# A change to a kernel

A Trainium2 kernel in Tile for eight cores. Each change is traced through the code before it is run; then its result is given, and at the end why.

## The inputs

From the reference program:

~~~python
D_MODEL = 1024
BATCH = 1
SEQ = 512
DEPTH = 1
HEAD_DIM = 64
D_MIX = D_MODEL
D_MOBA = D_MIX // 2
D_RET = D_MIX - D_MOBA
N_HEADS_MOBA = D_MOBA // HEAD_DIM
N_HEADS_RET = D_RET // HEAD_DIM
N_PROJ = 3 * D_MOBA + 4 * D_RET
MOBA_BLOCK = 256
MOBA_TOPK = 3
Q_BLOCK = 128
RET_CHUNK = 256
REL_BUCKETS = 32
REL_MAX_DIST = 128
ROPE_BASE = 10000.0
D_FF = ((8 * D_MODEL // 3 + 255) // 256) * 256
CONV_WIDTH = 3
EPS = 1e-6
NEG = -1e30
kernel_name = 'hybrid_moba_retention_block'
_drawn_inputs = setup_float32
def setup_float32(seed: int = 0) -> dict:
    key = jax.random.key(0)
    ks = jax.random.split(key, 12)
    L = DEPTH
    def nrm(k, shape, scale):
        return jax.random.normal(k, shape, jnp.float32) * scale
    return {
        'x': nrm(ks[0], (BATCH, SEQ, D_MODEL), 1.0),
        'norm_mix_pre': 1.0 + nrm(ks[1], (L, D_MODEL), 0.05),
        'w_in': nrm(ks[2], (L, D_MODEL, N_PROJ), D_MODEL ** -0.5),
        'rel_bias': nrm(ks[3], (REL_BUCKETS, N_HEADS_MOBA), 0.5),
        'w_out': nrm(ks[4], (L, D_MIX, D_MODEL), D_MIX ** -0.5),
        'norm_mix_post': 1.0 + nrm(ks[5], (L, D_MODEL), 0.05),
        'norm_ffn_pre': 1.0 + nrm(ks[6], (L, D_MODEL), 0.05),
        'w_up': nrm(ks[7], (L, D_MODEL, 2 * D_FF), D_MODEL ** -0.5),
        'conv_w': nrm(ks[8], (L, CONV_WIDTH, 2 * D_FF), CONV_WIDTH ** -0.5),
        'conv_b': nrm(ks[9], (L, 2 * D_FF), 0.02),
        'w_down': nrm(ks[10], (L, D_FF, D_MODEL), D_FF ** -0.5),
        'norm_ffn_post': 1.0 + nrm(ks[11], (L, D_MODEL), 0.05),
    }
def setup_float32(seed=0):
    import zlib
    import numpy as np
    out = dict(_drawn_inputs(seed))
    spreads = {}
    factors = {'conv_b': 3.396}
    for name, (base, spread) in spreads.items():
        noise = np.random.default_rng([zlib.crc32(name.encode()), seed]).standard_normal(out[name].shape)
        drawn = base * np.exp(spread * noise) if base else spread * noise
        out[name] = __import__('jax').numpy.asarray(drawn.astype(out[name].dtype))
    for name, factor in factors.items():
        out[name] = (out[name] * factor).astype(out[name].dtype)
    return out
def setup_inputs():
    return {k: jnp.asarray(v).astype(jnp.bfloat16) for k, v in setup_float32(0).items()}
~~~

## The kernel

This version passes the check below.

~~~python
import math
import ml_dtypes
import numpy as np
import concourse.bass as bass
from concourse import mybir
A = mybir.AluOpType
F = mybir.ActivationFunctionType
AX = mybir.AxisListType
BF = mybir.dt.bfloat16
F32 = mybir.dt.float32
E = mybir.EngineType
GROUPS = [list(range(8))]
EPS = 1e-6
MT = (128, 128, 96)
def input_shard_spec():
    return {"rel_bias": (None, ("core_a", "core_b", "hbm"))}
def _consts():
    bf = ml_dtypes.bfloat16
    n = np.arange(512)
    nf = np.maximum(n, 1).astype(np.float32)
    large = 16 + (np.log(nf / np.float32(16)) / np.float32(math.log(8.0)) * np.float32(16)).astype(np.int32)
    bucket = np.where(n < 16, n, np.minimum(large, 31))
    onehot = np.zeros((33, 640), np.float32)
    for u in range(640):
        onehot[bucket[511 - u] if u <= 511 else 32, u] = 1.0
    inv = np.float32(10000.0) ** (-np.arange(0, 64, 2, dtype=np.float32) / np.float32(64))
    ang = np.arange(512, dtype=np.float32)[None, :] * inv[:, None].astype(np.float32)
    cos, sin = np.cos(ang).astype(np.float64), np.sin(ang).astype(np.float64)
    tab = np.zeros((8, 128, 1024))
    for h in range(8):
        lg = math.log(1.0 - 2.0 ** (-5.0 - h))
        qd = np.exp((n - 256) * lg)[None, :]
        kd = np.exp((256 - n) * lg)[None, :] / 8
        tab[h, :, :512] = np.concatenate([cos * qd, cos * qd, cos * kd, cos * kd], 0)
        tab[h, :, 512:] = np.concatenate([sin * qd, sin * qd, sin * kd, sin * kd], 0)
    rot = np.zeros((128, 128), np.float32)
    for b in (0, 64):
        for m in range(32):
            rot[b + m + 32, b + m] = -1.0
            rot[b + m, b + m + 32] = 1.0
    ident = np.eye(128, dtype=np.float32)
    flip = ident[::-1].copy()
    p = np.arange(128)
    mask = (p[None, :] >= p[:, None]).astype(np.float32)
    quad = (p[:, None] % 32 == p[None, :] % 32).astype(np.float32)
    sel = (np.arange(4)[:, None] == p[None, :] // 32).astype(np.float32)
    mats = np.concatenate([ident, flip, rot, mask], 1)
    return mats.astype(bf), onehot.astype(bf), tab.astype(bf), quad, sel.astype(bf)
def kernel(tc, ins, outs):
    nc = tc.nc
    out = outs[0]
    x = ins["x"][0]
    w_in, w_out, w_up, w_down = ins["w_in"][0], ins["w_out"][0], ins["w_up"][0], ins["w_down"][0]
    mats_np, onehot_np, tab_np, quad_np, sel_np = _consts()
    mats_d = nc.inline_tensor(mats_np, name="mats")
    onehot_d = nc.inline_tensor(onehot_np, name="onehot")
    tab_d = nc.inline_tensor(tab_np, name="tabs")
    quad_d = nc.inline_tensor(quad_np, name="quadm")
    sel_d = nc.inline_tensor(sel_np, name="selm")
    r_dram = nc.dram_tensor("r_scratch", [640], BF)
    pid = nc.sync.partition_id()
    pidg = nc.gpsimd.partition_id()
    with tc.sbuf_pool(name="sb", bufs=1) as sb, tc.psum_pool(name="pt", bufs=2) as ppt, tc.psum_pool(name="pm", bufs=6) as ppm:
        def S(shape, dt, name):
            return sb.tile(shape, dt, name=name)
        def MM():
            return ppm.tile([128, 512], F32, name="mm")
        def TP():
            return ppt.tile([128, 1024], BF, name="tp")
        def load(eng, dst, s):
            eng.dma_start(out=dst, in_=s)
        bulk = []
        def bulk_load(dst, s):
            d = nc.sync.dma_start(out=dst, in_=s)
            if len(bulk) >= 3:
                tc.add_manual_dep(d.ins, bulk[-3].ins.name, mybir.DependencyInfo(mybir.DependencyClass.Sync, mybir.DependencyReason.SCHED_ONLY))
            bulk.append(d)
        start = tc.manual_schedule(engines={E.PE, E.Activation, E.DVE, E.SP})
        start.__enter__()
        mats = S([128, 512], BF, "mats")
        nc.scalar.dma_start(out=mats[:], in_=mats_d[:])
        nc.scalar.preload_act_table_set("natural_log_exp_and_others")
        ident, flip, rot, cmask = (mats[:, 128 * i:128 * i + 128] for i in range(4))
        wz = S([128, 512], BF, "wz")
        nc.vector.memset(wz[:], 0.0)
        rb = S([33, 1], BF, "rb")
        nc.vector.memset(rb[:], -1e30)
        eps = S([128, 1], F32, "eps")
        nc.vector.memset(eps[:], EPS)
        oneh = S([33, 640], BF, "oneh")
        nc.gpsimd.dma_start(out=oneh[:], in_=onehot_d[:])
        prow = S([8, 128], BF, "prow")
        xs = []
        for i in range(4):
            t = S([128, 1024], BF, f"xs{i}")
            load(nc.sync, t[:], x[i * 128:(i + 1) * 128, :])
            xs.append(t)
            if i == 0:
                load(nc.sync, prow[:], ins["norm_mix_pre"][0].rearrange("(k p) -> k p", p=128))
            if i == 1:
                load(nc.sync, rb[0:32, :], ins["rel_bias"][:, :])
        win = S([128, 8, 7, 64], BF, "win")
        wiv = w_in.rearrange("(k p) (g c) -> p k g c", p=128, c=512)
        for k in range(8):
            load(nc.sync, win[:, k], wiv[:, k, :, bass.ds(pid * 64, 64)])
        tab = S([128, 1024], BF, "tab")
        load(nc.sync, tab[:], tab_d[:][bass.ds(pid, 1)].rearrange("o p f -> (o p) f"))
        hb = S([128, 512], BF, "hb")
        base = r_dram[:]
        hb_src = bass.AP(base.tensor, base.offset, [[1, 128], [1, 512]])
        def rsqrt(dst, src, tmp):
            nc.scalar.activation(tmp, src, F.Ln, bias=eps[:])
            nc.scalar.activation(dst, tmp, F.Exp, scale=-0.5)
        def warm(n, ps=None):
            ps = MM() if ps is None else ps
            for _ in range(n):
                nc.tensor.matmul(ps[:], lhsT=wz[:, 0:128], rhs=wz[:], start=True, stop=True)
        warm(6)
        pc = TP()
        nc.tensor.transpose(pc[:, 0:8], prow[:], ident[0:8, 0:8])
        gcol = S([128, 16], F32, "gcol")
        nc.vector.tensor_copy(out=gcol[:, 0:8], in_=pc[:, 0:8])
        gb = S([128, 8, 128], BF, "gb")
        nc.gpsimd.tensor_copy(out=gb[:], in_=gcol[:, 0:8].unsqueeze(2).to_broadcast([128, 8, 128]))
        quad = S([128, 128], F32, "quad")
        load(nc.gpsimd, quad[:], quad_d[:])
        sel = S([4, 128], BF, "sel")
        load(nc.gpsimd, sel[:], sel_d[:])
        gp = S([4, 2, 256], BF, "gp")
        load(nc.gpsimd, gp[:, 0], ins["norm_mix_post"][0].rearrange("(q c) -> q c", q=4))
        load(nc.gpsimd, gp[:, 1], ins["norm_ffn_post"][0].rearrange("(q c) -> q c", q=4))
        xres = S([128, 2, 256], BF, "xres")
        xv = x.rearrange("(h s) (q c) -> q s h c", h=2, q=4)
        for q in range(4):
            load(nc.gpsimd, xres[32 * q:32 * q + 32], xv[q][bass.ds(pidg * 32, 32)])
        prow2 = S([8, 128], BF, "prow2")
        load(nc.gpsimd, prow2[:], ins["norm_ffn_pre"][0].rearrange("(k p) -> k p", p=128))
        cwrow = S([4, 2, 352], BF, "cwrow")
        cwv = ins["conv_w"][0].rearrange("j (g n) -> j g n", g=2)
        cbv = ins["conv_b"].rearrange("j (g n) -> j g n", g=2)
        load(nc.gpsimd, cwrow[0:3], cwv[:, :, bass.ds(pidg * 352, 352)])
        load(nc.gpsimd, cwrow[3:4], cbv[:, :, bass.ds(pidg * 352, 352)])
        hT0 = S([128, 8, 512], BF, "hT0")
        ssq = S([128, 4], F32, "ssq")
        lnv = S([128, 4], F32, "lnv")
        rstd = S([128, 4], F32, "rstd")
        junk = S([128, 1024], BF, "junk")
        def norm_x(h):
            for i in (2 * h, 2 * h + 1):
                nc.scalar.activation(junk[:], xs[i][:], F.Square, scale=1.0 / 32, accum_out=ssq[:, i:i + 1])
            rsqrt(rstd[:, 2 * h:2 * h + 2], ssq[:, 2 * h:2 * h + 2], lnv[:, 2 * h:2 * h + 2])
            for i in (2 * h, 2 * h + 1):
                nc.vector.tensor_scalar(out=xs[i][:], in0=xs[i][:], scalar1=rstd[:, i:i + 1], scalar2=None, op0=A.mult)
        def trans_x(*tiles):
            for i in tiles:
                tp = TP()
                for k in range(8):
                    nc.tensor.transpose(tp[:, k * 128:(k + 1) * 128], xs[i][:, k * 128:(k + 1) * 128], ident)
                nc.vector.tensor_tensor(out=hT0[:, :, i * 128:(i + 1) * 128], in0=tp[:].rearrange("p (k s) -> p k s", k=8), in1=gb[:], op=A.mult)
        Tp = [None, None]
        VG = [None, None]
        def proj(h, ks):
            if Tp[h] is None:
                Tp[h], VG[h] = MM(), MM()
            hs_ = slice(256 * h, 256 * h + 256)
            for k in ks:
                st, sp = k == 0, k == 7
                nc.tensor.matmul(Tp[h][:, 256:512], lhsT=win[:, k, 3:5, :], rhs=hT0[:, k, hs_], start=st, stop=sp, skip_group_check=True)
                nc.tensor.matmul(Tp[h][:, 0:256], lhsT=win[:, k, 0:2, :], rhs=hT0[:, k, hs_], start=False, stop=sp, skip_group_check=True)
                for ii in range(2):
                    i = 2 * h + ii
                    lh = hT0[:, k, i * 128:(i + 1) * 128]
                    nc.tensor.matmul(VG[h][:, ii * 192:ii * 192 + 64], lhsT=lh, rhs=win[:, k, 2, :], start=st and ii == 0, stop=sp, skip_group_check=True)
                    nc.tensor.matmul(VG[h][:, ii * 192 + 64:ii * 192 + 192], lhsT=lh, rhs=win[:, k, 5:7, :], start=False, stop=sp, skip_group_check=True)
        qm, km = S([64, 512], BF, "qm"), S([64, 512], BF, "km")
        qr, kr = S([64, 512], BF, "qr"), S([64, 512], BF, "kr")
        vv = S([128, 4, 128], BF, "vv")
        mx, sm, ri = S([128, 4], F32, "mx"), S([128, 4], F32, "sm"), S([128, 4], F32, "ri")
        st6, mv = S([128, 4, 6], F32, "st6"), S([128, 4, 2], F32, "mv")
        lny, ry = S([128, 4], F32, "lny"), S([128, 4], F32, "ry")
        sil = S([128, 4, 64], F32, "sil")
        yn = S([128, 4, 64], F32, "yn")
        yR = [S([128, 8, 32], BF, f"yR{h}") for h in range(2)]
        a_mark = {}
        def scores(sp, c0, i, start):
            n = 128 * (i + 1)
            nc.tensor.matmul(sp[:, c0:c0 + n], lhsT=flip, rhs=hb[:, 512 - n:512], start=start, stop=False, skip_group_check=True)
            nc.tensor.matmul(sp[:, c0:c0 + n], lhsT=qm[:, i * 128:(i + 1) * 128], rhs=km[:, 0:n], start=False, stop=True, skip_group_check=True)
            return sp[:, c0:c0 + n]
        def softmax(i, s):
            n = 128 * (i + 1)
            nc.vector.tensor_reduce(out=mx[:, i:i + 1], in_=s, axis=AX.X, op=A.max, negate=True)
            P = S([128, n], BF, f"P{i}")
            nc.scalar.activation(P[:], s, F.Exp, bias=mx[:, i:i + 1], accum_out=sm[:, i:i + 1])
            return P
        def transP(i, P, eng):
            n = 128 * (i + 1)
            tp = TP()
            for j in range(i + 1):
                a_mark[f"PT{i // 2}"] = nc.tensor.transpose(tp[:, j * 128:(j + 1) * 128], P[:, j * 128:(j + 1) * 128], ident)
            PT = S([128, n], BF, f"PT{i}")
            if eng == "a":
                nc.scalar.activation(PT[:], tp[:, 0:n], F.Copy)
            else:
                nc.vector.tensor_copy(out=PT[:], in_=tp[:, 0:n])
            return PT
        def attention(h):
            hs_ = slice(256 * h, 256 * h + 256)
            i0, i2 = 2 * h, slice(2 * h, 2 * h + 2)
            T, V = Tp[h], VG[h]
            V3 = V[:, 0:384].rearrange("p (i c) -> p i c", i=2)
            raw = S([128, 256], BF, f"raw{h}")
            nc.scalar.activation(raw[:], T[:, 256:512], F.Copy)
            nc.scalar.activation(qm[:, hs_], T[0:64, 0:256], F.Copy, scale=0.125)
            yield "evac"
            m1, m2 = S([128, 256], BF, f"m1{h}"), S([128, 256], BF, f"m2{h}")
            nc.vector.tensor_tensor(out=m1[:], in0=raw[:], in1=tab[:, 256 * h:256 * h + 256], op=A.mult)
            sw = MM()
            nc.tensor.matmul(sw[:, 0:256], lhsT=rot, rhs=raw[:], start=True, stop=True)
            nc.vector.tensor_tensor(out=m2[:], in0=sw[:, 0:256], in1=tab[:, 512 + 256 * h:768 + 256 * h], op=A.mult)
            nc.vector.tensor_tensor(out=qr[:, hs_], in0=m1[0:64], in1=m2[0:64], op=A.add)
            nc.vector.tensor_tensor(out=kr[:, hs_], in0=m1[64:128], in1=m2[64:128], op=A.add)
            nc.vector.tensor_copy(out=km[:, hs_], in_=T[64:128, 0:256])
            yield "rot"
            s0t = MM()
            s0 = scores(s0t, 0, i0, True)
            s1 = scores(s0t, 128, i0 + 1, False) if h == 0 else scores(MM(), 0, i0 + 1, True)
            P0 = softmax(i0, s0)
            P1 = softmax(i0 + 1, s1)
            nc.vector.reciprocal(out=ri[:, i2], in_=sm[:, i2])
            yield "scores"
            at = S([128, 4, 256], BF, f"at{h}")
            aps = [MM() for _ in range(h + 1)]
            for j in list(range(2 * h, 2 * h + 2)) + list(range(2 * h)):
                off = 128 if j == 2 * h + 1 else 0
                c0 = 256 * (j % 2) + off
                nc.tensor.matmul(aps[j // 2][:, c0:256 * (j % 2) + 256], lhsT=kr[:, j * 128:(j + 1) * 128], rhs=qr[:, 256 * h + off:256 * h + 256], start=j % 2 == 0, stop=True, skip_group_check=True)
            j = 2 * h
            nc.vector.tensor_tensor(out=at[:, j, 0:128], in0=aps[h][:, 0:128], in1=cmask, op=A.mult)
            nc.scalar.activation(at[:, j, 128:256], aps[h][:, 128:256], F.Copy)
            nc.vector.tensor_tensor(out=at[:, j + 1, 128:256], in0=aps[h][:, 384:512], in1=cmask, op=A.mult)
            if h:
                nc.scalar.activation(at[:, 0:2, :], aps[0][:].rearrange("p (j c) -> p j c", j=2), F.Copy)
            nc.vector.tensor_copy(out=vv[:, i2], in_=V3[:, :, 0:128])
            yield "retA"
            gc, e = S([128, 2, 64], F32, f"gc{h}"), S([128, 2, 64], F32, f"ge{h}")
            nc.vector.tensor_scalar(out=gc[:], in0=V3[:, :, 128:192], scalar1=-80.0, scalar2=None, op0=A.max)
            nc.scalar.activation(e[:], gc[:], F.Exp, scale=-1.0)
            nc.scalar.activation(e[:], e[:], F.Ln, bias=1.0)
            nc.scalar.activation(e[:], e[:], F.Exp, scale=-1.0)
            (nc.gpsimd if h == 0 else nc.vector).tensor_tensor(out=sil[:, i2], in0=gc[:], in1=e[:], op=A.mult)
            yield "gate"
            YO = MM()
            Yv = YO[:, 0:128].rearrange("p (i c) -> p i c", i=2)
            Ov = s0t[:, 384:512].rearrange("p (i c) -> p i c", i=2)
            for ii in range(2):
                i = 2 * h + ii
                for j in range(i + 1):
                    nc.tensor.matmul(Yv[:, ii], lhsT=at[:, j, ii * 128:ii * 128 + 128], rhs=vv[:, j, 64:128], start=ii == 0 and j == 0, stop=j == i, skip_group_check=True)
            for i in (i0, i0 + 1):
                nc.vector.bn_stats(out=st6[:, i, :], in_=Yv[:, i - i0])
            for i in (i0, i0 + 1):
                nc.vector.bn_aggr(out=mv[:, i, :], in_=st6[:, i, :])
            rsqrt(ry[:, i2], mv[:, i2, 1], lny[:, i2])
            yield "Y"
            PT0 = transP(i0, P0, "v")
            PT1 = transP(i0 + 1, P1, "a")
            yield "PT"
            ycat = S([128, 2, 128], BF, f"ycat{h}")
            nc.vector.tensor_tensor(out=yn[:, i2], in0=Yv, in1=mv[:, i2, 0:1].to_broadcast([128, 2, 64]), op=A.subtract)
            nc.vector.tensor_tensor(out=sil[:, i2], in0=sil[:, i2], in1=ry[:, i2].unsqueeze(2).to_broadcast([128, 2, 64]), op=A.mult)
            nc.vector.tensor_tensor(out=ycat[:, :, 64:128], in0=yn[:, i2], in1=sil[:, i2], op=A.mult)
            for ii, PT in ((0, PT0), (1, PT1)):
                i = 2 * h + ii
                for j in range(i + 1):
                    nc.tensor.matmul(Ov[:, ii], lhsT=PT[:, j * 128:(j + 1) * 128], rhs=vv[:, j, 0:64], start=ii == 0 and j == 0, stop=j == i, skip_group_check=True)
            nc.vector.tensor_tensor(out=ycat[:, :, 0:64], in0=Ov, in1=ri[:, i2].unsqueeze(2).to_broadcast([128, 2, 64]), op=A.mult)
            yield "PV"
            yT = S([128, 8, 32], BF, f"yT{h}")
            tp = TP()
            for ii in range(2):
                nc.tensor.transpose(tp[:, ii * 128:(ii + 1) * 128], ycat[:, ii, :], ident)
            nc.vector.tensor_copy(out=yT[:].rearrange("p a b -> p (a b)"), in_=tp[:, 0:256])
            a2a(yR[h][:], yT[:])
            yield "send"
        def a2a(dst, src):
            with tc.collective(replica_groups=GROUPS, shared_outs=[dst], sems=1) as cc:
                (r,) = cc.sems
                inc = cc.remote_dma_broadcast_einops(dst, src, remote_sem=r, rearrange="R p S f -> S p R f")
                cc.wait_inc(r, inc, acquire=[dst])
        def gather(dst, src):
            with tc.collective(replica_groups=GROUPS, shared_outs=[dst], sems=1) as cc:
                (r,) = cc.sems
                inc = cc.remote_dma_broadcast_einops(dst, src, remote_sem=r, repeat="R p f -> S p R f")
                cc.wait_inc(r, inc, acquire=[dst])
        cw = S([128, 6, 4], F32, "cw")
        gpb = S([128, 2, 256], BF, "gpb")
        halo = S([128, 6, 2], F32, "halo")
        def params():
            pc2 = TP()
            nc.tensor.transpose(pc2[:, 32:40], prow2[:], ident[0:8, 0:8])
            nc.vector.tensor_copy(out=gcol[:, 8:16], in_=pc2[:, 32:40])
            for g in range(2):
                for t in range(3):
                    nc.tensor.transpose(pc2[0:MT[t], (g * 3 + t) * 4:(g * 3 + t) * 4 + 4], cwrow[:, g, 128 * t:128 * t + MT[t]], ident[0:4, 0:4])
            for g in range(2):
                nc.vector.tensor_copy(out=cw[:, g * 3:g * 3 + 2, :], in_=pc2[:, g * 12:g * 12 + 8].rearrange("p (t j) -> p t j", j=4))
                nc.vector.tensor_copy(out=cw[0:96, g * 3 + 2, :], in_=pc2[0:96, g * 12 + 8:g * 12 + 12])
            gpp = MM()
            nc.tensor.matmul(gpp[:], lhsT=sel[:], rhs=gp[:].rearrange("q a c -> q (a c)"), start=True, stop=True)
            nc.scalar.activation(gpb[:], gpp[:].rearrange("p (a c) -> p a c", a=2), F.Copy)
            nc.vector.memset(halo[:], 0.0)
        x2 = [S([128, 256], F32, f"x2{h}") for h in range(2)]
        hT = [S([128, 8, 256], BF, f"hT{h}") for h in range(2)]
        def sq(src, name):
            q = S([128, 1], F32, name + "q")
            j = S([128, 256], BF, name + "j")
            nc.scalar.activation(j[:], src, F.Square, scale=1.0 / 32, accum_out=q[:])
            return q
        def total(q, name):
            pp = TPF()
            nc.tensor.matmul(pp[:, 0:1], lhsT=quad[:], rhs=q[:], start=True, stop=True, skip_group_check=True)
            ln, rs = S([128, 1], F32, name + "l"), S([128, 1], F32, name + "r")
            rsqrt(rs[:], pp[:, 0:1], ln[:])
            return rs
        def TPF():
            return MM()
        def wout(h):
            z = MM()
            for k in range(8):
                for q in range(4):
                    nc.tensor.matmul(z[32 * q:32 * q + 32, 0:256], lhsT=yR[h][:, k, :], rhs=wo[:, k, 256 * q:256 * q + 256], start=k == 0, stop=k == 7, tile_position=(0, 32 * q))
            yield "z"
            zt = S([128, 256], F32, f"zt{h}")
            q1 = sq(z[:, 0:256], f"n1{h}")
            nc.vector.tensor_tensor(out=zt[:], in0=z[:, 0:256], in1=gpb[:, 0], op=A.mult)
            r1 = total(q1, f"n1{h}")
            nc.vector.scalar_tensor_tensor(out=x2[h][:], in0=zt[:], scalar=r1[:], in1=xres[:, h], op0=A.mult, op1=A.add)
            yield "n1"
            r2 = total(sq(x2[h][:], f"n2{h}"), f"n2{h}")
            hn = S([128, 256], BF, f"hn{h}")
            nc.vector.tensor_scalar(out=hn[:], in0=x2[h][:], scalar1=r2[:], scalar2=None, op0=A.mult)
            yield "n2"
            tp = TP()
            for c in range(2):
                nc.tensor.transpose(tp[:, c * 128:(c + 1) * 128], hn[:, c * 128:(c + 1) * 128], ident)
            hs = S([128, 8, 32], BF, f"hs{h}")
            nc.vector.tensor_tensor(
                out=hs[:].rearrange("p (q c) r -> p c q r", c=2),
                in0=tp[:, 0:256].rearrange("p (c q r) -> p c q r", c=2, q=4),
                in1=gcol[:, 8:16].rearrange("p (q c) -> p c q", c=2).unsqueeze(3).to_broadcast([128, 2, 4, 32]), op=A.mult)
            gather(hT[h][:], hs[:].rearrange("p k r -> p (k r)"))
            yield "hs"
        fs = [[None] * 3, [None] * 3]
        cv = {}
        def up(h, t, g):
            M = MT[t]
            ps = MM()
            hv = hT[h][:].rearrange("p R (k r) -> p R k r", k=8)
            for k in range(8):
                nc.tensor.matmul(ps[0:M, 2:258].rearrange("p (R r) -> p R r", R=8), lhsT=wup[:, k, g, 128 * t:128 * t + M], rhs=hv[:, :, k, :], start=k == 0, stop=k == 7)
            gi = g * 3 + t
            c = cw[0:M, gi, :]
            u = S([128, 256], F32, f"u{h}{t}{g}")
            nc.scalar.activation(ps[0:M, 0:2], halo[0:M, gi], F.Copy)
            nc.scalar.activation(u[0:M, :], ps[0:M, 2:258], F.Identity, bias=c[:, 3:4], scale=c[:, 2:3])
            if h == 0:
                nc.scalar.activation(halo[0:M, gi], ps[0:M, 256:258], F.Copy)
            nc.vector.scalar_tensor_tensor(out=u[0:M, :], in0=ps[0:M, 1:257], scalar=c[:, 1:2], in1=u[0:M, :], op0=A.mult, op1=A.add)
            uo = u if g == 0 else S([128, 256], BF, f"ub{h}{t}")
            nc.vector.scalar_tensor_tensor(out=uo[0:M, :], in0=ps[0:M, 0:256], scalar=c[:, 0:1], in1=u[0:M, :], op0=A.mult, op1=A.add)
            cv[h, t, g] = uo
        def act(h, t):
            M = MT[t]
            ga = S([128, 256], BF, f"ga{h}{t}")
            nc.scalar.activation(ga[0:M, :], cv[h, t, 0][0:M, :], F.Gelu_apprx_tanh)
            f = S([128, 256], BF, f"f{h}{t}")
            if M < 128:
                nc.gpsimd.memset(f[M:128, :], 0.0)
            nc.vector.tensor_tensor(out=f[0:M, :], in0=ga[0:M, :], in1=cv[h, t, 1][0:M, :], op=A.mult)
            fR = S([128, 8, 32], BF, f"fR{h}{t}")
            a2a(fR[:], f[:].rearrange("p (R r) -> p R r", R=8))
            fs[h][t] = fR
        def down(h, t, y2):
            for R in range(8):
                for q in range(4):
                    nc.tensor.matmul(y2[32 * q:32 * q + 32, 0:256], lhsT=fs[h][t][0:MT[t], R, :], rhs=wd[t][0:MT[t], R, 256 * q:256 * q + 256], start=t == 0 and R == 0, stop=t == 2 and R == 7, tile_position=(0, 32 * q))
        oR = [S([128, 8, 256], BF, f"oR{h}") for h in range(2)]
        def finish(h, y2):
            q3 = sq(y2[:, 0:256], f"n3{h}")
            yt = S([128, 256], F32, f"yt{h}")
            nc.vector.tensor_tensor(out=yt[:], in0=y2[:, 0:256], in1=gpb[:, 1], op=A.mult)
            r3 = total(q3, f"n3{h}")
            o = S([128, 256], BF, f"o{h}")
            nc.vector.scalar_tensor_tensor(out=o[:], in0=yt[:], scalar=r3[:], in1=x2[h][:], op0=A.mult, op1=A.add)
            gather(oR[h][:], o[:])
        def store(h):
            ov = out[0].rearrange("(h R r) (q c) -> h q r R c", h=2, R=8, q=4)
            for q in range(4):
                eng = nc.sync if h == 0 or q % 2 == 0 else nc.scalar
                eng.dma_start(out=ov[h, q], in_=oR[h][32 * q:32 * q + 32])
        norm_x(0)
        rrow = S([1, 640], BF, "rrow")
        for c in range(2):
            rp = MM()
            nc.tensor.matmul(rp[0:1, 0:320], lhsT=rb[:], rhs=oneh[:, c * 320:(c + 1) * 320], start=True, stop=True)
            nc.scalar.activation(rrow[:, c * 320:(c + 1) * 320], rp[0:1, 0:320], F.Copy)
        nc.gpsimd.dma_start(out=r_dram[:].rearrange("(o n) -> o n", o=1), in_=rrow[:])
        nc.sync.dma_start(out=hb[:], in_=hb_src)
        wo = S([128, 8, 1024], BF, "wo")
        wov = w_out.rearrange("(h r p) d -> h p r d", p=64, h=2)
        for c in range(4):
            for h in range(2):
                load(nc.sync, wo[64 * h:64 * h + 64, 2 * c:2 * c + 2], wov[h][:, 2 * c:2 * c + 2])
        wup = S([128, 8, 2, 352], BF, "wup")
        wuv = w_up.rearrange("(k p) (g n) -> p k g n", p=128, g=2)
        for kk in range(4):
            for g in range(2):
                bulk_load(wup[:, 2 * kk:2 * kk + 2, g], wuv[:, 2 * kk:2 * kk + 2, g, bass.ds(pid * 352, 352)])
        wd = []
        for t in range(3):
            w = S([128, 8, 1024], BF, f"wd{t}")
            for R in range(8):
                bulk_load(w[0:MT[t], R], w_down[352 * R + 128 * t:352 * R + 128 * t + MT[t], :])
            wd.append(w)
        warm(5)
        trans_x(0, 1)
        norm_x(1)
        proj(0, range(0, 4))
        trans_x(2)
        proj(0, range(4, 8))
        trans_x(3)
        Tp[1], VG[1] = MM(), MM()
        start.__exit__(None, None, None)
        mid = tc.manual_schedule(engines={E.PE})
        mid.__enter__()
        a0, a1 = attention(0), attention(1)
        next(a0)
        proj(1, range(0, 1))
        next(a0)
        proj(1, range(1, 2))
        next(a0)
        proj(1, range(2, 3))
        next(a0)
        next(a0)
        proj(1, range(3, 5))
        next(a0)
        proj(1, range(5, 6))
        next(a0)
        proj(1, range(6, 8))
        next(a1)
        next(a0)
        next(a1)
        next(a0)
        next(a1)
        next(a1)
        next(a1)
        next(a1)
        next(a1)
        params()
        w0, w1 = wout(0), wout(1)
        next(w0)
        next(a1)
        next(w0)
        next(a1)
        next(w0)
        next(w0)
        mid.__exit__(None, None, None)
        end = tc.manual_schedule(engines={E.PE, E.Activation, E.DVE, E.SP})
        end.__enter__()
        next(w1)
        up(0, 0, 0)
        next(w1)
        up(0, 0, 1)
        up(0, 1, 0)
        next(w1)
        up(0, 1, 1)
        next(w1)
        nc.scalar.preload_act_table_set("gelu_apprx_tanh_and_others")
        act(0, 0)
        act(0, 1)
        for h, t in ((0, 2), (1, 0), (1, 1), (1, 2)):
            up(h, t, 0)
            up(h, t, 1)
            act(h, t)
        nc.scalar.preload_act_table_set("natural_log_exp_and_others")
        y0, y1 = MM(), MM()
        for t in range(3):
            down(0, t, y0)
        for t in range(2):
            down(1, t, y1)
        finish(0, y0)
        down(1, 2, y1)
        store(0)
        finish(1, y1)
        store(1)
        end.__exit__(None, None, None)
~~~

## The check

Each version is built for the chip and then run in the instruction-level simulator with its race detector on. The run must end, and the outputs must be finite and agree with the reference within bounds. A version can fail by a data race, a semaphore race, a deadlock, NaN or inf, wrong values, a read of memory that it has not written, or a refusal by the build. The simulator fills memory that was never written with NaN and refuses most reads of bytes that still belong to an earlier tile. Tile gives a tile its slot at its first write; tiles of one tag take their slots in the order in which the code first writes them, while other ready work may be reordered; a deadlock over slots is found when the kernel is built.

## Change 1, to the kernel above

~~~diff
--- before.py
+++ after.py
@@ -75,7 +75,7 @@
             if len(bulk) >= 3:
                 tc.add_manual_dep(d.ins, bulk[-3].ins.name, mybir.DependencyInfo(mybir.DependencyClass.Sync, mybir.DependencyReason.SCHED_ONLY))
             bulk.append(d)
-        start = tc.manual_schedule(engines={E.PE, E.Activation, E.DVE, E.SP})
+        start = tc.manual_schedule(engines={E.PE, E.Activation, E.DVE, E.SP, E.Pool})
         start.__enter__()
         mats = S([128, 512], BF, "mats")
         nc.scalar.dma_start(out=mats[:], in_=mats_d[:])
@@ -172,14 +172,16 @@
                     lh = hT0[:, k, i * 128:(i + 1) * 128]
                     nc.tensor.matmul(VG[h][:, ii * 192:ii * 192 + 64], lhsT=lh, rhs=win[:, k, 2, :], start=st and ii == 0, stop=sp, skip_group_check=True)
                     nc.tensor.matmul(VG[h][:, ii * 192 + 64:ii * 192 + 192], lhsT=lh, rhs=win[:, k, 5:7, :], start=False, stop=sp, skip_group_check=True)
-        qm, km = S([64, 512], BF, "qm"), S([64, 512], BF, "km")
-        qr, kr = S([64, 512], BF, "qr"), S([64, 512], BF, "kr")
+        qm, km = S([128, 512], BF, "qm"), S([128, 512], BF, "km")
+        qr, kr = S([128, 512], BF, "qr"), S([128, 512], BF, "kr")
+        for w in (qm, km, qr, kr):
+            nc.gpsimd.memset(w[64:128, :], 0.0)
         vv = S([128, 4, 128], BF, "vv")
         mx, sm, ri = S([128, 4], F32, "mx"), S([128, 4], F32, "sm"), S([128, 4], F32, "ri")
-        st6, mv = S([128, 4, 6], F32, "st6"), S([128, 4, 2], F32, "mv")
+        mv = S([128, 4], F32, "mv")
         lny, ry = S([128, 4], F32, "lny"), S([128, 4], F32, "ry")
         sil = S([128, 4, 64], F32, "sil")
-        yn = S([128, 4, 64], F32, "yn")
+        yn = S([128, 4, 64], BF, "yn")
         yR = [S([128, 8, 32], BF, f"yR{h}") for h in range(2)]
         a_mark = {}
         def scores(sp, c0, i, start):
@@ -187,12 +189,6 @@
             nc.tensor.matmul(sp[:, c0:c0 + n], lhsT=flip, rhs=hb[:, 512 - n:512], start=start, stop=False, skip_group_check=True)
             nc.tensor.matmul(sp[:, c0:c0 + n], lhsT=qm[:, i * 128:(i + 1) * 128], rhs=km[:, 0:n], start=False, stop=True, skip_group_check=True)
             return sp[:, c0:c0 + n]
-        def softmax(i, s):
-            n = 128 * (i + 1)
-            nc.vector.tensor_reduce(out=mx[:, i:i + 1], in_=s, axis=AX.X, op=A.max, negate=True)
-            P = S([128, n], BF, f"P{i}")
-            nc.scalar.activation(P[:], s, F.Exp, bias=mx[:, i:i + 1], accum_out=sm[:, i:i + 1])
-            return P
         def transP(i, P, eng):
             n = 128 * (i + 1)
             tp = TP()
@@ -211,24 +207,28 @@
             V3 = V[:, 0:384].rearrange("p (i c) -> p i c", i=2)
             raw = S([128, 256], BF, f"raw{h}")
             nc.scalar.activation(raw[:], T[:, 256:512], F.Copy)
-            nc.scalar.activation(qm[:, hs_], T[0:64, 0:256], F.Copy, scale=0.125)
-            yield "evac"
+            nc.scalar.activation(qm[0:64, hs_], T[0:64, 0:256], F.Copy, scale=0.125)
+            yield "raw"
+            gc, e = S([128, 2, 64], F32, f"gc{h}"), S([128, 2, 64], F32, f"ge{h}")
+            nc.vector.tensor_scalar(out=gc[:], in0=V3[:, :, 128:192], scalar1=-80.0, scalar2=None, op0=A.max)
+            vs = S([128, 2], F32, f"vs{h}")
+            nc.vector.tensor_reduce(out=vs[:], in_=V3[:, :, 64:128], axis=AX.X, op=A.add)
+            nc.vector.tensor_copy(out=vv[:, i2, 0:64], in_=V3[:, :, 0:64])
+            nc.vector.scalar_tensor_tensor(out=vv[:, i2, 64:128], in0=vs[:].unsqueeze(2).to_broadcast([128, 2, 64]), scalar=-1.0 / 64, in1=V3[:, :, 64:128], op0=A.mult, op1=A.add)
+            nc.scalar.activation(e[:], gc[:], F.Exp, scale=-1.0)
+            nc.scalar.activation(e[:], e[:], F.Ln, bias=1.0)
+            nc.scalar.activation(e[:], e[:], F.Exp, scale=-1.0)
+            nc.gpsimd.tensor_tensor(out=sil[:, i2], in0=gc[:], in1=e[:], op=A.mult)
+            yield "gate"
             m1, m2 = S([128, 256], BF, f"m1{h}"), S([128, 256], BF, f"m2{h}")
             nc.vector.tensor_tensor(out=m1[:], in0=raw[:], in1=tab[:, 256 * h:256 * h + 256], op=A.mult)
             sw = MM()
             nc.tensor.matmul(sw[:, 0:256], lhsT=rot, rhs=raw[:], start=True, stop=True)
             nc.vector.tensor_tensor(out=m2[:], in0=sw[:, 0:256], in1=tab[:, 512 + 256 * h:768 + 256 * h], op=A.mult)
-            nc.vector.tensor_tensor(out=qr[:, hs_], in0=m1[0:64], in1=m2[0:64], op=A.add)
-            nc.vector.tensor_tensor(out=kr[:, hs_], in0=m1[64:128], in1=m2[64:128], op=A.add)
-            nc.vector.tensor_copy(out=km[:, hs_], in_=T[64:128, 0:256])
+            nc.vector.tensor_tensor(out=qr[0:64, hs_], in0=m1[0:64], in1=m2[0:64], op=A.add)
+            nc.vector.tensor_tensor(out=kr[0:64, hs_], in0=m1[64:128], in1=m2[64:128], op=A.add)
+            nc.vector.tensor_copy(out=km[0:64, hs_], in_=T[64:128, 0:256])
             yield "rot"
-            s0t = MM()
-            s0 = scores(s0t, 0, i0, True)
-            s1 = scores(s0t, 128, i0 + 1, False) if h == 0 else scores(MM(), 0, i0 + 1, True)
-            P0 = softmax(i0, s0)
-            P1 = softmax(i0 + 1, s1)
-            nc.vector.reciprocal(out=ri[:, i2], in_=sm[:, i2])
-            yield "scores"
             at = S([128, 4, 256], BF, f"at{h}")
             aps = [MM() for _ in range(h + 1)]
             for j in list(range(2 * h, 2 * h + 2)) + list(range(2 * h)):
@@ -241,15 +241,16 @@
             nc.vector.tensor_tensor(out=at[:, j + 1, 128:256], in0=aps[h][:, 384:512], in1=cmask, op=A.mult)
             if h:
                 nc.scalar.activation(at[:, 0:2, :], aps[0][:].rearrange("p (j c) -> p j c", j=2), F.Copy)
-            nc.vector.tensor_copy(out=vv[:, i2], in_=V3[:, :, 0:128])
-            yield "retA"
-            gc, e = S([128, 2, 64], F32, f"gc{h}"), S([128, 2, 64], F32, f"ge{h}")
-            nc.vector.tensor_scalar(out=gc[:], in0=V3[:, :, 128:192], scalar1=-80.0, scalar2=None, op0=A.max)
-            nc.scalar.activation(e[:], gc[:], F.Exp, scale=-1.0)
-            nc.scalar.activation(e[:], e[:], F.Ln, bias=1.0)
-            nc.scalar.activation(e[:], e[:], F.Exp, scale=-1.0)
-            (nc.gpsimd if h == 0 else nc.vector).tensor_tensor(out=sil[:, i2], in0=gc[:], in1=e[:], op=A.mult)
-            yield "gate"
+            yield "A"
+            s0t = MM()
+            s0 = scores(s0t, 0, i0, True)
+            s1 = scores(s0t, 128, i0 + 1, False) if h == 0 else scores(MM(), 0, i0 + 1, True)
+            yield "S"
+            nc.vector.tensor_reduce(out=mx[:, i0:i0 + 1], in_=s0, axis=AX.X, op=A.max, negate=True)
+            nc.vector.tensor_reduce(out=mx[:, i0 + 1:i0 + 2], in_=s1, axis=AX.X, op=A.max, negate=True)
+            P0 = S([128, 128 * (i0 + 1)], BF, f"P{i0}")
+            nc.scalar.activation(P0[:], s0, F.Exp, bias=mx[:, i0:i0 + 1], accum_out=sm[:, i0:i0 + 1])
+            yield "P0"
             YO = MM()
             Yv = YO[:, 0:128].rearrange("p (i c) -> p i c", i=2)
             Ov = s0t[:, 384:512].rearrange("p (i c) -> p i c", i=2)
@@ -257,23 +258,27 @@
                 i = 2 * h + ii
                 for j in range(i + 1):
                     nc.tensor.matmul(Yv[:, ii], lhsT=at[:, j, ii * 128:ii * 128 + 128], rhs=vv[:, j, 64:128], start=ii == 0 and j == 0, stop=j == i, skip_group_check=True)
-            for i in (i0, i0 + 1):
-                nc.vector.bn_stats(out=st6[:, i, :], in_=Yv[:, i - i0])
-            for i in (i0, i0 + 1):
-                nc.vector.bn_aggr(out=mv[:, i, :], in_=st6[:, i, :])
-            rsqrt(ry[:, i2], mv[:, i2, 1], lny[:, i2])
+            for ii in range(2):
+                nc.scalar.activation(yn[:, i0 + ii], Yv[:, ii], F.Square, scale=0.125, accum_out=mv[:, i0 + ii:i0 + ii + 1])
             yield "Y"
+            P1 = S([128, 128 * (i0 + 2)], BF, f"P{i0 + 1}")
+            nc.scalar.activation(P1[:], s1, F.Exp, bias=mx[:, i0 + 1:i0 + 2], accum_out=sm[:, i0 + 1:i0 + 2])
+            yield "P1"
+            rsqrt(ry[:, i2], mv[:, i2], lny[:, i2])
+            yield "ry"
             PT0 = transP(i0, P0, "v")
-            PT1 = transP(i0 + 1, P1, "a")
-            yield "PT"
+            yield "T0"
+            PT1 = transP(i0 + 1, P1, "v")
+            yield "T1"
             ycat = S([128, 2, 128], BF, f"ycat{h}")
-            nc.vector.tensor_tensor(out=yn[:, i2], in0=Yv, in1=mv[:, i2, 0:1].to_broadcast([128, 2, 64]), op=A.subtract)
-            nc.vector.tensor_tensor(out=sil[:, i2], in0=sil[:, i2], in1=ry[:, i2].unsqueeze(2).to_broadcast([128, 2, 64]), op=A.mult)
-            nc.vector.tensor_tensor(out=ycat[:, :, 64:128], in0=yn[:, i2], in1=sil[:, i2], op=A.mult)
+            for ii in range(2):
+                nc.vector.scalar_tensor_tensor(out=ycat[:, ii, 64:128], in0=Yv[:, ii], scalar=ry[:, i0 + ii:i0 + ii + 1], in1=sil[:, i0 + ii], op0=A.mult, op1=A.mult)
+            yield "yr"
             for ii, PT in ((0, PT0), (1, PT1)):
                 i = 2 * h + ii
                 for j in range(i + 1):
                     nc.tensor.matmul(Ov[:, ii], lhsT=PT[:, j * 128:(j + 1) * 128], rhs=vv[:, j, 0:64], start=ii == 0 and j == 0, stop=j == i, skip_group_check=True)
+            nc.vector.reciprocal(out=ri[:, i2], in_=sm[:, i2])
             nc.vector.tensor_tensor(out=ycat[:, :, 0:64], in0=Ov, in1=ri[:, i2].unsqueeze(2).to_broadcast([128, 2, 64]), op=A.mult)
             yield "PV"
             yT = S([128, 8, 32], BF, f"yT{h}")
@@ -317,14 +322,14 @@
             j = S([128, 256], BF, name + "j")
             nc.scalar.activation(j[:], src, F.Square, scale=1.0 / 32, accum_out=q[:])
             return q
-        def total(q, name):
-            pp = TPF()
+        def tot(q):
+            pp = MM()
             nc.tensor.matmul(pp[:, 0:1], lhsT=quad[:], rhs=q[:], start=True, stop=True, skip_group_check=True)
-            ln, rs = S([128, 1], F32, name + "l"), S([128, 1], F32, name + "r")
-            rsqrt(rs[:], pp[:, 0:1], ln[:])
-            return rs
-        def TPF():
-            return MM()
+            return pp
+        def rs(pp, name):
+            ln, r = S([128, 1], F32, name + "l"), S([128, 1], F32, name + "r")
+            rsqrt(r[:], pp[:, 0:1], ln[:])
+            return r
         def wout(h):
             z = MM()
             for k in range(8):
@@ -334,10 +339,14 @@
             zt = S([128, 256], F32, f"zt{h}")
             q1 = sq(z[:, 0:256], f"n1{h}")
             nc.vector.tensor_tensor(out=zt[:], in0=z[:, 0:256], in1=gpb[:, 0], op=A.mult)
-            r1 = total(q1, f"n1{h}")
+            p1 = tot(q1)
+            yield "n1a"
+            r1 = rs(p1, f"n1{h}")
             nc.vector.scalar_tensor_tensor(out=x2[h][:], in0=zt[:], scalar=r1[:], in1=xres[:, h], op0=A.mult, op1=A.add)
             yield "n1"
-            r2 = total(sq(x2[h][:], f"n2{h}"), f"n2{h}")
+            p2 = tot(sq(x2[h][:], f"n2{h}"))
+            yield "n2a"
+            r2 = rs(p2, f"n2{h}")
             hn = S([128, 256], BF, f"hn{h}")
             nc.vector.tensor_scalar(out=hn[:], in0=x2[h][:], scalar1=r2[:], scalar2=None, op0=A.mult)
             yield "n2"
@@ -390,10 +399,10 @@
             q3 = sq(y2[:, 0:256], f"n3{h}")
             yt = S([128, 256], F32, f"yt{h}")
             nc.vector.tensor_tensor(out=yt[:], in0=y2[:, 0:256], in1=gpb[:, 1], op=A.mult)
-            r3 = total(q3, f"n3{h}")
+            r3 = rs(tot(q3), f"n3{h}")
             o = S([128, 256], BF, f"o{h}")
             nc.vector.scalar_tensor_tensor(out=o[:], in0=yt[:], scalar=r3[:], in1=x2[h][:], op0=A.mult, op1=A.add)
-            gather(oR[h][:], o[:])
+            return o
         def store(h):
             ov = out[0].rearrange("(h R r) (q c) -> h q r R c", h=2, R=8, q=4)
             for q in range(4):
@@ -405,7 +414,7 @@
             rp = MM()
             nc.tensor.matmul(rp[0:1, 0:320], lhsT=rb[:], rhs=oneh[:, c * 320:(c + 1) * 320], start=True, stop=True)
             nc.scalar.activation(rrow[:, c * 320:(c + 1) * 320], rp[0:1, 0:320], F.Copy)
-        nc.gpsimd.dma_start(out=r_dram[:].rearrange("(o n) -> o n", o=1), in_=rrow[:])
+        nc.scalar.dma_start(out=r_dram[:].rearrange("(o n) -> o n", o=1), in_=rrow[:])
         nc.sync.dma_start(out=hb[:], in_=hb_src)
         wo = S([128, 8, 1024], BF, "wo")
         wov = w_out.rearrange("(h r p) d -> h p r d", p=64, h=2)
@@ -427,55 +436,51 @@
         trans_x(0, 1)
         norm_x(1)
         proj(0, range(0, 4))
-        trans_x(2)
+        trans_x(2, 3)
         proj(0, range(4, 8))
-        trans_x(3)
         Tp[1], VG[1] = MM(), MM()
         start.__exit__(None, None, None)
-        mid = tc.manual_schedule(engines={E.PE})
-        mid.__enter__()
-        a0, a1 = attention(0), attention(1)
-        next(a0)
-        proj(1, range(0, 1))
-        next(a0)
-        proj(1, range(1, 2))
-        next(a0)
-        proj(1, range(2, 3))
-        next(a0)
-        next(a0)
-        proj(1, range(3, 5))
-        next(a0)
-        proj(1, range(5, 6))
-        next(a0)
-        proj(1, range(6, 8))
-        next(a1)
-        next(a0)
-        next(a1)
-        next(a0)
-        next(a1)
-        next(a1)
-        next(a1)
-        next(a1)
-        next(a1)
-        params()
-        w0, w1 = wout(0), wout(1)
-        next(w0)
-        next(a1)
-        next(w0)
-        next(a1)
-        next(w0)
-        next(w0)
-        mid.__exit__(None, None, None)
         end = tc.manual_schedule(engines={E.PE, E.Activation, E.DVE, E.SP})
         end.__enter__()
-        next(w1)
+        a0, a1 = attention(0), attention(1)
+        w0, w1 = wout(0), wout(1)
+        def go(g, *names):
+            for n in names:
+                got = next(g)
+                assert got == n, (got, n)
+        go(a0, "raw", "gate", "rot")
+        proj(1, range(0, 3))
+        go(a0, "A", "S", "P0", "Y")
+        proj(1, range(3, 5))
+        go(a0, "P1", "ry", "T0")
+        proj(1, range(5, 6))
+        go(a0, "T1")
+        proj(1, range(6, 7))
+        go(a0, "yr", "PV")
+        proj(1, range(7, 8))
+        go(a0, "send")
+        go(a1, "raw", "gate", "rot", "A")
+        go(w0, "z")
+        go(a1, "S")
+        go(w0, "n1a")
+        go(a1, "P0", "Y")
+        go(w0, "n1")
+        go(a1, "P1")
+        params()
+        go(w0, "n2a")
+        go(a1, "ry", "T0")
+        go(w0, "n2", "hs")
+        go(a1, "T1", "yr", "PV", "send")
+        warm(5)
+        go(w1, "z", "n1a")
         up(0, 0, 0)
-        next(w1)
+        go(w1, "n1")
         up(0, 0, 1)
+        go(w1, "n2a")
         up(0, 1, 0)
-        next(w1)
+        go(w1, "n2")
         up(0, 1, 1)
-        next(w1)
+        go(w1, "hs")
         nc.scalar.preload_act_table_set("gelu_apprx_tanh_and_others")
         act(0, 0)
         act(0, 1)
@@ -489,9 +494,15 @@
             down(0, t, y0)
         for t in range(2):
             down(1, t, y1)
-        finish(0, y0)
+        o0 = finish(0, y0)
         down(1, 2, y1)
+        o1 = finish(1, y1)
+        with tc.collective(replica_groups=GROUPS, shared_outs=[oR[0][:], oR[1][:]], sems=2) as cc:
+            ra, rb_ = cc.sems
+            ia = cc.remote_dma_broadcast_einops(oR[0][:], o0[:], remote_sem=ra, repeat="R p f -> S p R f")
+            ib = cc.remote_dma_broadcast_einops(oR[1][:], o1[:], remote_sem=rb_, repeat="R p f -> S p R f")
+            cc.wait_inc(ra, ia, acquire=[oR[0][:]])
+            cc.wait_inc(rb_, ib, acquire=[oR[1][:]])
         store(0)
-        finish(1, y1)
         store(1)
         end.__exit__(None, None, None)
~~~

### Trace

1. Hunks in order.
- `start` now also holds `E.Pool` in code order.
- `qm, km, qr, kr` grow to 128 partitions, and `nc.gpsimd.memset` zeroes rows 64 to 127. `mv` becomes [128, 4], `st6` goes, `yn` becomes BF.
- `softmax` is removed and its parts move into `attention`.
- `attention` is reordered: raw, gate with centred `vv`, then rot, A, S, P0, Y, P1, ry, T0, T1, yr, PV, send. It uses tags `mm` and `tp`.
- `total` splits into `tot` and `rs`; `wout` gains the yields `n1a` and `n2a`.
- `finish` returns `o`. The `r_dram` store moves from gpsimd to scalar. `trans_x(2, 3)` is merged.
- `mid` goes and `end` covers the region with a new order through `go`; `params()` moves.
- One collective with two semaphores replaces two gathers.

2. Padded operands. `qm[:, i * 128:(i + 1) * 128]` now contracts over 128 rows. Rows 0 to 63 come from `nc.scalar.activation(qm[0:64, hs_], ...)`, rows 64 to 127 from `nc.gpsimd.memset(w[64:128, :], 0.0)`. For h = 0, `km[:, 0:n]` with n up to 256 reads only columns that h = 0 wrote. For h = 1, n = 512 also uses the new half. `kr[0:64]` takes `m1[64:128]` and `m2[64:128]`, two SBUF inputs starting in the same quadrant. Every row read is written first.

3. Centring. `vs` sums 64 columns of V; `vv[:, i2, 64:128]` is V minus the mean. Y is a linear mix of rows of `vv`, so each row of Y has mean zero up to rounding. `F.Square` with `scale=0.125` sums (Y/8)^2 = sum Y^2/64, the variance, into `mv`. `rsqrt(ry, mv, lny)` then gives the same factor as bn_aggr did, and `yr` multiplies Y, `ry` and `sil`. Each `scalar_tensor_tensor` has one PSUM tensor input, which the Trainium skill's PSUM page allows. No fault.

4. Could the `mm` tag, six slots, lock up?
- Entering `end`, Tp0 and VG0 are live. VG0 is last read at gate, Tp0 at rot (`km` copy); `sw` makes three.
- `proj(1, range(0, 3))` writes Tp1, VG1. Then come aps (three), s0t, and YO: at most five live.
- In a0, YO ends at yr, s0t at PV.
- For h = 1: sw, then two aps with VG1 already done and Tp1 ending at rot; z; s0t plus a second score tile; pp; YO.
- After n1a z is done, so s0t, s1, pp and YO are four.
- After P1 s1 is free and `gpp` fits. No cycle by slot count.
- `tp` tiles are each evacuated right after being filled, with two slots.

5. Does `Ov`, sharing the bank of `s0t`, destroy scores? Its `start=True` clears bits over the bank, not data, as the Trainium skill's PSUM page states. P0 and P1 have been computed from s0 and s1 before `PV` in code order anyway. For h = 1, `s0t` holds 384 columns of scores and `Ov` uses 384 to 511. For h = 0, s0 is 0 to 127 and s1 128 to 383. Disjoint columns; no loss.

6. The `r_dram` store on scalar follows the two ACT copies into `rrow`; `hb` is loaded on sync after it in code order, through the same DRAM tensor. The Pool order in `start` is loads, the `gb` copy, more loads, memsets; `gb` waits on DVE's `gcol`, which waits on a PE transpose and not on any later Pool work. Both close.

7. Merged collective: each destination has its own semaphore and wait (`ra, ia` with `oR[0]`, `rb_, ib` with `oR[1]`), and `o0`, `o1` are both written before it. `store(0)` and `store(1)` follow. Closed by `cc.wait_inc(rb_, ib, acquire=[oR[1][:]])`.

8. The move of `params()`. It writes, among others, `nc.scalar.activation(gpb[:], gpp[:]...)`, `gcol[:, 8:16]`, `cw` and `halo`. Before the change it ran ahead of `w0, w1 = wout(0), wout(1)`. Who reads those bytes now, and when? The new order is:
- `go(w0, "z")`: the matmuls into z.
- `go(a1, "S")`.
- `go(w0, "n1a")`: resumes after `yield "z"` and emits `sq`, then `nc.vector.tensor_tensor(out=zt[:], in0=z[:, 0:256], in1=gpb[:, 0], op=A.mult)`, then `tot(q1)`.
- `go(a1, "P0", "Y")`, `go(w0, "n1")`, `go(a1, "P1")`.
- `params()`.

So the `zt` multiply of h = 0 is emitted before the sole writer of `gpb`.

9. Can another line or a reordering rescue it? `gpb = S([128, 256 * 2 ...])` in the form `S([128, 2, 256], BF, "gpb")` only names the tile; no memset or load writes it. `params` is a plain function, not a generator, so its instructions are emitted only at the call. A dependency is derived from program order: the read at `n1a` has no earlier writer, and the write in `params()` becomes a later write that must come after the read. `end` moreover keeps DVE and Activation in code order. A slot is given at the first write, so at the read the tile has neither a slot nor data. Certain for h = 0, on every core and every schedule.

10. Remaining reads of `params` outputs: `gcol[:, 8:16]` is read at `go(w0, "n2", "hs")`, after `params()`; `cw` and `halo` in `up`, later; `gpb` in w1 and `finish`, later. `xres` is loaded in `start`. Only `gpb[:, 0]` in w0 is early.

11. Weighing. The arithmetic, slots, banks and semaphores hold. The one certain fault is the read of `gpb[:, 0]` before any write. It would give NaN in `zt` if it went on, but the read itself is met first. The forecast is a failure by a read of memory never written.

Verdict before the run: it reads memory that it has not written, or goes out of bounds (chance of passing: 3 in 100).

### Result

The version read memory that it had not written, or went out of bounds.

~~~text
concourse.bass_interp.WorkerFailure: Worker process crashed during simulation: 1 (exit code 1), 2 (exit code 1), 3 (exit code 1), 4 (exit code 1), 5 (exit code 1), 6 (exit code 1), 7 (exit code 1), 8 (exit code 1)
Worker 1 raised RuntimeError: Attempt to read data for sbuf tensor gpb_198 (id: 48) accessed memory that's uninitialized
(The other workers' errors are in this exception's `raised`, and on stderr.)
~~~

## Trying a fix

Steps 8 and 9 found it: `gpb_198` in the message is the tile `gpb`, read by the `zt` multiply inside `go(w0, "n1a")`. Its writer, `params()`, must be called before that line; hoisting the call keeps the new interleaving otherwise whole.

~~~diff
--- before.py
+++ after.py
@@ -463,9 +463,9 @@
         go(w0, "z")
         go(a1, "S")
+        params()
         go(w0, "n1a")
         go(a1, "P0", "Y")
         go(w0, "n1")
         go(a1, "P1")
-        params()
         go(w0, "n2a")
         go(a1, "ry", "T0")
~~~

The copy into `gpb` now precedes both of its readers. At the new place `z`, `s0t` and the second score tile are live, so `gpp` is the fourth of six `mm` slots and `pp` the fifth at most; `pc2` is emptied inside `params()`. The inputs of `params()` are loaded in `start`. What remains is a fault later in the run that the first one hid, in the merged collective or in the values, and neither looks likely. Chance of passing: 88 in 100.

The patched version passed the check.

The run confirms that calling `params()` ahead of `go(w0, "n1a")` is enough for the check; the patched version was not run on a chip. The patch cures the fault. It gives up only the late place of `params()`, after `go(a1, "P1")`; the rest of change 1 stays. A call just before `go(w0, "z")` would also put the write first. No run tested the other hunks alone.

## Why change 1 failed

Tile derives dependencies from the accesses in the order in which the code emits them, so a write emitted later cannot feed an earlier read. The rule comes from Tile's model, and the run agrees with it. Before the change, `params()` stood ahead of `w0, w1 = wout(0), wout(1)`, which protected every reader in `wout`.

A chip would be harmed (not run): `zt` for h = 0 would be scaled by whatever bytes stood there, and `x2[0]` would be wrong without an error wherever they differ from the intended values.

The trace in hindsight. The forecast was right, and for the right cause. Steps 8 and 9 decided it.

Step 4's "at most five live" holds as a bound: after `proj(1, range(0, 3))` only Tp1 and VG1 need to be held, and one `aps` tile, `s0t` and `YO` make five of six slots even when `aps`, whose last reads are emitted before the first write of `s0t`, is counted throughout. Its "aps (three)" is right only as a running count: `range(h + 1)` gives one tile for h = 0.

Step 9 misquotes the tile as "S([128, 256 * 2 ...])", then gives the true form, `S([128, 2, 256], BF, "gpb")`.

The failing version reached the simulator, so its build found no deadlock over slots; the patched version's pass settles the doubts on padding and the merged collective in the simulator.

To carry over. When a change reorders generator steps or moves a setup call such as `params()`, list each tile that call alone writes and check that every first read of it is emitted after the call.
